# A change to a kernel

A Trainium2 kernel in Tile. Each change is traced through the code before it is run; then its result is given, and at the end why.

## The inputs

From the reference program:

~~~python
D_MODEL = 1024
BATCH = 1
SEQ = 256
DEPTH = 2
HEAD_DIM = 64
POOL_WIDTH = D_MODEL // 4
POOL_WINDOWS = (2, 4, 8, 16)
N_POOL_GROUPS = len(POOL_WINDOWS)
POOL_GROUP_DIM = POOL_WIDTH // N_POOL_GROUPS
CONV_WIDTH = (3 * D_MODEL) // 8
CONV_KERNEL = 31
SGU_WIDTH = D_MODEL - POOL_WIDTH - CONV_WIDTH
SGU_HEADS = SGU_WIDTH // HEAD_DIM
CHUNK = 128
D_MIX = POOL_WIDTH + CONV_WIDTH + SGU_WIDTH
D_IN = POOL_WIDTH + 2 * CONV_WIDTH + 2 * SGU_WIDTH
D_FF = ((8 * D_MODEL // 3 + 127) // 128) * 128
N_EXPERTS = 8
TOP_K = 2
D_FF_EXPERT = 7 * D_MODEL // 2
N_MOD = 6
EPS = 1e-6
CTX_LEN = 256
GRID_W = 64
HG_WIDTH = D_MODEL // 2
HG_DIM = 128
HG_HEADS = HG_WIDTH // HG_DIM
CHUNK_2 = 64
DA_WIDTH = D_MODEL // 4
DA_HEADS = 4
DA_V = DA_WIDTH // DA_HEADS
DA_QK = DA_V // 2
DA_QK_WIDTH = DA_HEADS * 2 * DA_QK
Q_BLOCK = 128
ROPE_THETA = 10000.0
ROPE_AXIS_DIM = DA_QK // 2
FT_WIDTH = D_MODEL // 4
FT_GROUPS = 4
MIX_WIDTH = HG_WIDTH + DA_WIDTH + FT_WIDTH
def setup_inputs(seed=0):
    out = dict(first_inputs(seed))
    for name, value in second_inputs(seed + 1).items():
        if name != "x":
            out[name + "_2"] = value
    return out
def setup_inputs(seed=0):
    import zlib
    import numpy as np
    out = dict(_drawn_inputs(seed))
    spreads = {}
    factors = {'conv_b': 5.903,
     'conv_ln_b': 4.011,
     'router_b': 4.011,
     'norm_g_2': 3.037,
     'hg_lb_logits_2': 8.0,
     'hg_onorm_2': 8.0,
     'da_subln_2': 8.0}
    for name, (base, spread) in spreads.items():
        noise = np.random.default_rng([zlib.crc32(name.encode()), seed]).standard_normal(out[name].shape)
        drawn = base * np.exp(spread * noise) if base else spread * noise
        out[name] = __import__('jax').numpy.asarray(drawn.astype(out[name].dtype))
    for name, factor in factors.items():
        out[name] = (out[name] * factor).astype(out[name].dtype)
    return out
~~~

## The kernel

This version passes the check below. Parts that the changes do not touch are left out, as marked.

~~~python
import math
from contextlib import ExitStack
import numpy as np
import concourse.bass as bass
import concourse.tile as tile
from concourse import mybir
F32 = mybir.dt.float32
F32R = mybir.dt.float32r
I32 = mybir.dt.int32
U8 = mybir.dt.uint8
AF = mybir.ActivationFunctionType
ALU = mybir.AluOpType
AX = mybir.AxisListType
P = 128
D = 1024
T = 256
DEPTH = 2
EPS = 1e-6
CONV_K = 31
HALO = CONV_K // 2
KO = [0, 1, 5, 6, 7, 2, 3, 4]
KO2 = [6, 7, 4, 5, 0, 1, 2, 3]
LEVELS = [64, 32, 16, 8, 4, 2, 1]
N_EXP = 8
LB_LAYER = 1
W_BUFS, H_BUFS, S_BUFS = (4, 4), (4, 3), (12, 21, 6, 8)
K_BUFS, G_BUFS, M_BUFS, A_BUFS, T_BUFS = (4, 3), (3, 3), (8, 5), (2, 2), (2, 1, 1)
PP_SPEC = []
for _l in range(2):
    PP_SPEC += [(f"gm{_l}", 8), (f"gf{_l}", 8), (f"psc{_l}", 2), (f"cw{_l}", 93), (f"cb{_l}", 3),
                (f"clg{_l}", 3), (f"clb{_l}", 3), (f"sb{_l}", 6), (f"g0_{_l}", 8), (f"g2_{_l}", 8),
                (f"ab{_l}", 32), (f"mb{_l}", 32)]
PP_SPEC += [("c", 8), ("c2", 16), ("rw", 64)]
PP_OFF = {}
_o = 0
for _n, _w in PP_SPEC:
    PP_OFF[_n] = (_o, _w)
    _o += _w
PP_W = _o
CC_SPEC = [("ident", 128), ("ones", 128), ("tri", 128), ("iota", 128), ("rev8", 8), ("psum", 3), ("pick1", 4), ("pick2", 8)]
CC_OFF = {}
_o = 0
for _n, _w in CC_SPEC:
    CC_OFF[_n] = (_o, _w)
    _o += _w
CC_W = _o
LATE = mybir.DependencyInfo(mybir.DependencyClass.Sync, mybir.DependencyReason.DATA)
class Mods:
    pass
class Res:
    def __init__(self, w, h, a, aw, e, sc, t, s, st, sa, sb, k, g, m):
        self.w, self.h, self.a, self.aw, self.e, self.sc, self.t = w, h, a, aw, e, sc, t
        self.s, self.st, self.sa, self.sb, self.k, self.g, self.m = s, st, sa, sb, k, g, m
        self.sl = st
        self.i = {}
    def turn(self, kind):
        pools = getattr(self, kind)
        i = self.i.get(kind, 0)
        self.i[kind] = i + 1
        return pools[i % len(pools)]
class Task:
    def __init__(self, b, gen, res, key):
        self.b, self.gen, self.res, self.key, self.at = b, gen, res, key, None
    def step(self, n=1):
        for _ in range(n):
            self.b.use(self.res, self.key)
            self.at = next(self.gen, "end")
        return self.at
    def run(self, label="end"):
        while self.at != label and self.step() != label:
            pass
class Builder:
    def __init__(self, tc, A, out, es, taps=None):
        self.tc, self.nc, self.A, self.out = tc, tc.nc, A, out
        self.taps = taps or {}
        E = es.enter_context
        def pool(name, bufs, **kw):
            return E(tc.tile_pool(name=name, bufs=bufs, **kw))
# ... lines 79 to 99 left out
        self.R = self.R0
# ... lines 101 to 104 left out
    def use(self, res, key):
        if self.key is not None:
            self.prio[self.key] = self.tc.cur_priority
        self.R, self.key = res, key
        self.tc.cur_priority = self.prio[key]
    def tile(self, pool, cols, dt=F32):
        self.n += 1
        return pool.tile([P, cols], dt, tag=pool.name, name=f"{pool.name}t{self.n}")
    @staticmethod
    def shaped(v, shape):
        v = v[:, :int(np.prod(shape))]
        if len(shape) == 2:
            v = v.rearrange("p (a b) -> p a b", a=shape[0])
        elif len(shape) == 3:
            v = v.rearrange("p (a b c) -> p a b c", a=shape[0], b=shape[1])
        return v
    def s2(self, *shape, dt=F32, pool=None):
        return self.shaped(self.tile(pool or self.R.s, 512, dt), shape)
    def st(self, *shape, dt=F32):
        return self.s2(*shape, dt=dt, pool=self.R.st)
    def sa(self, *shape, dt=F32):
        return self.s2(*shape, dt=dt, pool=self.R.sa)
    def sb(self, *shape, dt=F32):
        return self.s2(*shape, dt=dt, pool=self.R.sb)
    def k2(self, *shape):
        return self.s2(*shape, pool=self.R.k)
    def g1(self, w=256, dt=F32):
        return self.tile(self.R.g, 256, dt)[:, :w]
    def m1(self, w, dt=F32):
        return self.tile(self.R.m, 16, dt)[:, :w]
    def acc(self, *shape, kind="a"):
        return self.shaped(self.tile(self.R.turn(kind), 512), shape)
    def tp(self, *shape):
        return self.shaped(self.tile(self.R.turn("t"), 512), shape)
    ms = tp
    def dram(self, rows, cols=512):
        self.n += 1
        return self.dp.tile([rows, cols], F32, tag=f"dt{self.n}", name=f"dt{self.n}")
    def pp(self, name):
        o, w = PP_OFF[name]
        return self.ppt[:, o:o + w]
    def cc(self, name):
        o, w = CC_OFF[name]
        return self.cct[:, o:o + w]
    def tap(self, name, ap):
        if name in self.taps:
            self.nc.sync.dma_start(self.taps[name], ap)
    def tapx(self, name, xs):
        for t in range(2):
            for n in range(2):
                self.tap(f"{name}_{t}_{n}", xs[t][n])
    def wtile(self):
        return self.tile(self.R.turn("w"), 1024)
    def wload(self, dram):
        kt, n = dram.shape[1], dram.shape[2]
        v = self.wtile()[:, :kt * n].rearrange("p (k n) -> p k n", k=kt)
        self.nc.sync.dma_start(v, dram)
        return v
    def htile(self):
        return self.tile(self.R.turn("h"), 1024, F32R)
    def wparts(self, dram):
        kt, n = dram.shape[1], dram.shape[2]
        st = max(1, 1024 // n)
        for k0 in range(0, kt, st):
            ks = min(st, kt - k0)
            src = self.wload(dram[:, k0:k0 + ks])
            h, l = (self.shaped(self.htile(), (ks, n)) for _ in range(2))
            self.split(h, l, src)
            yield k0, ks, h, l
    def mm3(self, ps, lh, ll, rh, rl, first, last, start=None):
        mm = self.nc.tensor.matmul
        before = self.mark
        skip = start is not None
        i = mm(ps, lh, rh, start=start if skip else first, stop=False, skip_group_check=skip)
        if first:
            self.mark = i
            if start is False:
                self.tc.add_manual_dep(i.ins, before.ins.name, LATE, reason="order of the starts in a bank")
        mm(ps, lh, rl, start=False, stop=False, skip_group_check=skip)
        mm(ps, ll, rh, start=False, stop=last, skip_group_check=skip)
    def late(self, dma):
        self.tc.add_manual_dep(dma.ins, self.mark.ins.name, LATE, reason="buffers of loads that could go far ahead")
    def half_rsqrt(self, h, w):
        V = self.nc.vector
        j = self.m1(w, I32)
        V.tensor_scalar(j, h.bitcast(I32), -0.5, float(0x5F3759DF - 0x400000 - 2 ** 31), op0=ALU.mult, op1=ALU.add)
        y = j.bitcast(F32)
        for _ in range(3):
            t, z = self.m1(w), self.m1(w)
            V.tensor_tensor(t, y, y, op=ALU.mult)
            V.tensor_tensor(t, t, h, op=ALU.mult)
            V.scalar_tensor_tensor(z, t, 1.5, y, op0=ALU.subtract, op1=ALU.mult)
            y = z
        return y
    def rsqrt(self, x, w, n):
        h = self.m1(w)
        self.nc.vector.tensor_scalar(h, x, 0.5 / n, 0.5 * EPS, op0=ALU.mult, op1=ALU.add)
        return self.half_rsqrt(h, w)
    def sumsq(self, x, out):
        j = self.st(512)
        self.nc.scalar.activation(j, x, AF.Square, scale=math.sqrt(0.5 / D), accum_out=out)
    def rstd(self, ss):
        h = self.m1(2)
        self.nc.vector.scalar_tensor_tensor(h, ss[:, 0], 0.5 * EPS, ss[:, 1], op0=ALU.add, op1=ALU.add)
        return self.half_rsqrt(h, 2)
    def rstd_rows(self, xs):
        ss = self.m1(4).rearrange("p (n t) -> p n t", n=2)
        for t in range(2):
            for n in range(2):
                self.sumsq(xs[t][n], ss[:, n, t:t + 1])
        return self.rstd(ss)
    def split(self, out_h, out_l, src):
        self.nc.scalar.copy(out_h, src)
        self.nc.vector.tensor_sub(out_l, src, out_h)
    def xnorm(self, xs, pool=None):
        r = self.rstd_rows(xs)
        xn = [[None, None], [None, None]]
        for t in range(2):
            for n in range(2):
                y = self.s2(512, pool=pool or self.R.st)
                if n == 0:
                    self.nc.vector.tensor_scalar(y, xs[t][n], r[:, t:t + 1], None, op0=ALU.mult)
                else:
                    self.nc.scalar.activation(y, xs[t][n], AF.Copy, scale=r[:, t:t + 1])
                xn[t][n] = y
        return xn
    def affine_f32(self, ps, kp, Aff, Bff, pool=None):
        hf = self.s2(2, ps.shape[2], pool=pool or self.R.st)
        for q in range(2):
            k = 2 * kp + q
            if q == 0:
                self.nc.vector.tensor_scalar(hf[:, q], ps[:, q], Aff[:, k:k + 1], Bff[:, k:k + 1],
                                             op0=ALU.mult, op1=ALU.add)
            else:
                self.nc.scalar.activation(hf[:, q], ps[:, q], AF.Identity, scale=Aff[:, k:k + 1],
                                          bias=Bff[:, k:k + 1])
        return hf
    def affine_split(self, ps, kp, Aff, Bff, pool=None):
        hf = self.affine_f32(ps, kp, Aff, Bff)
        w = ps.shape[2]
        hh, hl = self.s2(2, w, dt=F32R, pool=pool), self.s2(2, w, dt=F32R, pool=pool)
        self.split(hh, hl, hf)
        return hh, hl
    def norm_affine(self, xs, Aff, Bff):
        xn = self.xnorm(xs)
        idn = self.cc("ident")
        H = []
# ... lines 252 to 260 left out
    def Hk(self, H, k, sl=slice(0, 256)):
        hh, hl = H[k // 2]
        return hh[:, k % 2, sl], hl[:, k % 2, sl]
    def conds(self):
        self.ct = self.cp.tile([P, 8, 32], F32, name="conds")
        self.nc.vector.memset(self.ct, 0.0)
        for name, o, n in (("c2", 0, 2), ("c", 2, 1)):
            self.nc.scalar.activation(self.ct[:, :, o:o + n], self.pp(name).rearrange("p (k c) -> p k c", k=8), AF.Silu)
    def new_mods(self, ncond, bias):
        m = Mods()
        m.nc = ncond
        m.psum = self.cc("psum")[:, 0:2] if ncond == 2 else self.cc("psum")[:, 2:3]
        m.pick = self.cc(f"pick{ncond}")
        m.bias = self.pp(bias).rearrange("p (a k) -> p a k", a=4)
        self.n += 1
        m.pp = self.cp.tile([P, 4, 8, ncond], F32, name=f"modpp{self.n}")
        m.gates = {}
        return m
    def gemv_step(self, m, c, A, name, l, grow):
        b, r = divmod(c, 6)
        if r < 4:
            self.shift_scale(m, b, r, A[f"{name}_s"][l, b, r])
        else:
            self.gate_row(m, b, r - 4, A[f"{name}_g"][l, b, r - 4], A[f"{name}_b"][l:l + 1], grow)
    def shift_scale(self, m, b, q, w_dram):
        nc, nr = self.nc, m.nc
        ps = self.acc(128)
# ... lines 288 to 301 left out
    def gate_row(self, m, b, half, w_dram, b_dram, grow):
        nc, nr = self.nc, m.nc
        V = nc.vector
        mi = 3 * b + 2
        ps = self.acc(512)
# ... lines 307 to 314 left out
        ps = self.tp(512)
# ... lines 316 to 326 left out
    def affine(self, m, which, i, gname):
        self.n += 1
        a = self.cp.tile([P, 8], F32, name=f"aff{self.n}")
        self.nc.vector.scalar_tensor_tensor(a, m.pp[:, 2 * which + 1, :, i], 1.0, self.pp(gname),
                                            op0=ALU.add, op1=ALU.mult)
        b = self.cp.tile([P, 8], F32, name=f"bff{self.n}")
        self.nc.vector.tensor_copy(b, m.pp[:, 2 * which, :, i])
        return a, b
    def proj(self, *a):
        for _ in self.proj_parts(*a):
            pass
    def proj_parts(self, H, w, n, evac, kind="a"):
        ps = [self.acc(n, kind=kind) for _ in range(2)]
        for pc in range(2):
            for k0, ks, h, l in self.wparts(w[:, pc * 4:pc * 4 + 4]):
                for t in range(2):
                    for j in range(ks):
                        k = pc * 4 + k0 + j
                        lh, ll = self.Hk(H, k, slice(t * 128, t * 128 + 128))
                        self.mm3(ps[t], lh, ll, h[:, j], l[:, j], k == 0, k == 7)
                yield
        for t in range(2):
            evac(t, ps[t])
    def glu_evac(self, ps, w=256):
        sg = self.g1()
        self.nc.scalar.activation(sg, ps[:, :256], AF.Silu)
        a = self.g1()
        self.nc.vector.tensor_mul(a, ps[:, 256:], sg)
        return a
    def ffn(self, H, gu, dn, nu, part, size=2):
        idn = self.cc("ident")
        act = {}
        secs = [range(u, min(nu, u + size)) for u in range(0, nu, size)]
        nsec = len(secs)
        def unit(u):
            ps = [self.acc(2, 256, kind="aw") for _ in range(2)]
            for pc in range(2):
                for k0, ks, h, l in self.wparts(gu[u][:, pc * 4:pc * 4 + 4]):
# ... lines 365 to 377 left out
        def down(si, n):
            sec = secs[si]
            ka, kb = 2 * sec[0], 2 * sec[-1] + 2
            ps = [self.acc(512, kind="aw") for _ in range(2)]
            for k1 in range(ka, kb, 4):
                for k0, ks, h, l in self.wparts(dn[n, :, k1:min(kb, k1 + 4)]):
# ... lines 384 to 398 left out
    def wout(self, M, w, korder, done):
# ... lines 400 to 407 left out
        for n in range(2):
            ps = [self.acc(512, kind="aw") for t in range(2)]
            for pc in range(2):
                for k0, ks, h, l in self.wparts(w[n, :, pc * 4:pc * 4 + 4]):
                    for t in range(2):
                        for j in range(ks):
                            i = pc * 4 + k0 + j
                            lh, ll = (x[:, t * 128:t * 128 + 128] for x in M[korder[i]])
                            self.mm3(ps[t], lh, ll, h[:, j], l[:, j], i == 0, i == 7)
            done(n, ps)
            yield
    def add_gated(self, xs, t, n, ps, G):
        V = self.nc.vector
        y = self.st(512)
        V.tensor_mul(y, ps, G)
        V.tensor_add(xs[t][n], y, xs[t][n])
    def mixer1(self, l, H, M):
        nc, A = self.nc, self.A
        V, S, idn = nc.vector, nc.scalar, self.cc("ident")
        mix = {}
        glu, gt = [], []
        for i in range(3):
            g = self.sa(288)
            nc.gpsimd.memset(g[:, 0:HALO], 0.0)
            nc.gpsimd.memset(g[:, HALO + T:2 * HALO + T], 0.0)
            gt.append(g)
        wa = A["win_a"][l]
        pool_a = []
        for i in range(4):
            ps = [self.acc(256) for _ in range(2)]
            for k0, ks, h, lw in self.wparts(wa[i]):
                for half in range(2):
                    for j in range(ks):
                        k = k0 + j
                        sl = slice(half * 128, half * 128 + 128)
                        if i < 3:
                            rh, rl = self.Hk(H, k)
                            self.mm3(ps[half], h[:, j, sl], lw[:, j, sl], rh, rl, k == 0, k == 7)
                        else:
                            lh, ll = self.Hk(H, k, sl)
                            self.mm3(ps[half], lh, ll, h[:, j], lw[:, j], k == 0, k == 7)
            if i < 3:
                sg = self.g1()
                S.activation(sg, ps[1], AF.Sigmoid)
                V.tensor_mul(gt[i][:, HALO:HALO + T], ps[0], sg)
            else:
                for t in range(2):
                    a = self.s2(256)
                    S.copy(a, ps[t])
                    pool_a.append(a)
            if i % 2:
                yield
            if i == 3:
                self.pooling(l, pool_a, mix)
        lng, lnb = self.k2(384), self.k2(384)
        nc.gpsimd.dma_start(lng, A["sgu_ln_g"][l:l + 1].to_broadcast([P, 384]))
        nc.gpsimd.dma_start(lnb, A["sgu_ln_b"][l:l + 1].to_broadcast([P, 384]))
        wb = A["win_b"][l]
        vln, us = [], []
        def v_evac(t, ps):
            st, mv = self.m1(6), self.m1(2)
            V.bn_stats(st, ps)
            V.bn_aggr(mv, st)
            r = self.rsqrt(mv[:, 1:2], 1, 1)
            x = self.s2(384)
            V.tensor_scalar(x, ps, mv[:, 0:1], r, op0=ALU.subtract, op1=ALU.mult)
            V.tensor_mul(x, x, lng)
            V.tensor_add(x, x, lnb)
            vln.append(x)
        def u_evac(t, ps):
            x = self.sa(384)
            S.copy(x, ps)
            us.append(x)
# ... lines 481 to 485 left out
        for j in range(2):
            nc.gpsimd.dma_start(sw[j], A["sgu_wT"][l, :, 3 * j:3 * j + 3])
        outc = []
        for t in range(2):
# ... lines 490 to 493 left out
            o = self.s2(384)
            sb = self.pp(f"sb{l}")
            for h in range(6):
                sl = slice(h * 64, h * 64 + 64)
                V.scalar_tensor_tensor(o[:, sl], pg[:, sl], sb[:, h:h + 1], us[t][:, sl], op0=ALU.add, op1=ALU.mult)
            outc.append(o)
        for c0, cn in ((0, 2), (2, 1)):
            ps = self.tp(cn, 256)
            for q in range(cn):
                for t in range(2):
                    nc.tensor.transpose(ps[:, q, t * 128:t * 128 + 128], outc[t][:, (c0 + q) * 128:(c0 + q + 1) * 128], idn)
            f = self.s2(cn, 256)
            S.copy(f, ps)
            for q in range(cn):
                mix[5 + c0 + q] = f
        yield
        cw, cb = self.pp(f"cw{l}"), self.pp(f"cb{l}")
        ys = []
        for i in range(3):
            y = self.g1()
            V.tensor_scalar(y, gt[i][:, 0:T], cw[:, i * 31:i * 31 + 1], cb[:, i:i + 1], op0=ALU.mult, op1=ALU.add)
            for j in range(1, CONV_K):
                V.scalar_tensor_tensor(y, gt[i][:, j:j + T], cw[:, i * 31 + j:i * 31 + j + 1], y,
                                       op0=ALU.mult, op1=ALU.add)
            ys.append(y)
        pt = [self.tp(384) for _ in range(2)]
        yn = []
        for t in range(2):
            for i in range(3):
                nc.tensor.transpose(pt[t][:, i * 128:i * 128 + 128], ys[i][:, t * 128:t * 128 + 128], idn)
            st, mv = self.m1(6), self.m1(2)
            V.bn_stats(st, pt[t])
            V.bn_aggr(mv, st)
            r = self.rsqrt(mv[:, 1:2], 1, 1)
            x = self.s2(384)
            V.tensor_scalar(x, pt[t], mv[:, 0:1], r, op0=ALU.subtract, op1=ALU.mult)
            yn.append(x)
        lg, lb = self.pp(f"clg{l}"), self.pp(f"clb{l}")
        for c0, cn in ((0, 2), (2, 1)):
            ps = self.tp(cn, 256)
            f = self.s2(cn, 256)
            for q in range(cn):
                i = c0 + q
                for t in range(2):
                    nc.tensor.transpose(ps[:, q, t * 128:t * 128 + 128], yn[t][:, i * 128:i * 128 + 128], idn)
                S.activation(f[:, q], ps[:, q], AF.Silu, bias=lb[:, i:i + 1], scale=lg[:, i:i + 1])
            ch, cl = self.s2(cn, 256, dt=F32R), self.s2(cn, 256, dt=F32R)
            self.split(ch, cl, f)
            for q in range(cn):
                mix[2 + c0 + q] = (ch[:, q], cl[:, q])
        M.update(mix)
        yield
    def pooling(self, l, pool_a, mix):
        nc, A = self.nc, self.A
        bands = [self.wload(A["bands"][:, t]) for t in range(2)]
        pw = self.k2(256)
        nc.gpsimd.dma_start(pw, A["pool_w"][l])
        psc = self.pp(f"psc{l}")
        o = self.s2(2, 256)
        for g2 in range(2):
            pd = self.tp(256)
            for gg in range(2):
                g = 2 * g2 + gg
                for t in range(2):
                    nc.tensor.matmul(pd[gg * 64:gg * 64 + 64], pool_a[t][:, g * 64:g * 64 + 64],
                                     bands[t][:, g], start=t == 0, stop=t == 1)
            df = self.g1()
            nc.scalar.copy(df, pd)
            po = self.tp(256)
            nc.tensor.matmul(po, pw[:, g2 * 128:g2 * 128 + 128], df, start=True, stop=True)
            nc.scalar.activation(o[:, g2], po, AF.Copy, scale=psc[:, g2:g2 + 1])
            mix[g2] = o
    def block1_mix(self, xs, m, l):
        a, b = self.affine(m, 0, 0, f"gm{l}")
        H = self.norm_affine(xs, a, b)
        self.M1 = M = {}
        yield
        yield from self.mixer1(l, H, M)
    def block1_out(self, xs, m, l):
        M = self.M1
        def done(n, ps):
            G = self.gate_bc(m, 2, 0, n)
            for t in range(2):
                self.add_gated(xs, t, n, ps[t], G)
        yield from self.wout(M, self.A["wout"][l], KO, done)
    def block1_ffn(self, xs, m):
        a, b = self.affine(m, 1, 0, "gf0")
        H = self.norm_affine(xs, a, b)
        yield
        G = [self.gate_bc(m, 5, 0, n) for n in range(2)]
        def part(si, nsec, t, n, ps):
            self.add_gated(xs, t, n, ps, G[n])
        yield from self.ffn(H, self.A["fgu"], self.A["fdn"], 11, part)
    def moe(self, xs, m):
        nc, A = self.nc, self.A
        Aff, Bff = self.affine(m, 1, 0, "gf1")
        V, S, idn, ones = nc.vector, nc.scalar, self.cc("ident"), self.cc("ones")
        xn = self.xnorm(xs, self.xpools[0])
        keep = []
        for kp in range(4):
# ... lines 594 to 599 left out
            keep.append(self.affine_f32(ps, kp, Aff, Bff, self.xpools[0]))
        rw = self.pp("rw").rearrange("p (k e) -> p k e", k=8)
        rb = self.m1(8)
        nc.gpsimd.dma_start(rb, A["router_b"][0:1].to_broadcast([P, 8]))
        lg = self.m1(16).rearrange("p (t e) -> p t e", t=2)
        for t in range(2):
# ... lines 606 to 609 left out
        def m28():
            return self.m1(16).rearrange("p (t e) -> p t e", t=2)
        def bc8(a):
            return a[:, :, None].to_broadcast([P, 2, 8])
        rev = self.cc("rev8")[:, None, :].to_broadcast([P, 2, 8])
        def top(v):
            mx = self.m1(2)
            V.tensor_reduce(mx, v, AX.X, ALU.max)
            c = m28()
            V.tensor_tensor(c, v, bc8(mx), op=ALU.is_ge)
            V.tensor_tensor(c, c, rev, op=ALU.mult)
            r = self.m1(2)
            V.tensor_reduce(r, c, AX.X, ALU.max)
            oh = m28()
            V.tensor_tensor(oh, rev, bc8(r), op=ALU.is_equal)
            return mx, oh
        m1_, oh1 = top(lg)
        l2 = m28()
        V.scalar_tensor_tensor(l2, oh1, -3.0e38, lg, op0=ALU.mult, op1=ALU.add)
        m2_, oh2 = top(l2)
        d = self.m1(2)
# ... lines 631 to 633 left out
        w1, w2 = self.m1(2), self.m1(2)
        V.tensor_scalar(w1, e2, 1.0, None, op0=ALU.add)
        V.reciprocal(w1, w1)
        V.tensor_mul(w2, e2, w1)
        cp = self.cp
        cw = cp.tile([P, 2, 8], F32, name="cw")
        sel = cp.tile([P, 2, 8], F32, name="sel")
        pos = cp.tile([P, 2, 8], F32, name="pos")
        t1 = m28()
        V.tensor_tensor(t1, oh1, bc8(w1), op=ALU.mult)
        V.tensor_tensor(cw, oh2, bc8(w2), op=ALU.mult)
        V.tensor_add(cw, cw, t1)
        V.tensor_add(sel, oh1, oh2)
        tri = self.cc("tri")
# ... lines 648 to 653 left out
        V.tensor_scalar(pos, pos, 1.0, None, op0=ALU.subtract)
        ps = self.ms(8)
# ... lines 656 to 659 left out
        cnt = cp.tile([P, 1], I32, name="cnt")
# ... lines 661 to 667 left out
        pos2 = cp.tile([P, 2, 8], F32, name="pos2")
        V.tensor_scalar(pos2, pos, 128.0, None, op0=ALU.subtract)
# ... lines 670 to 676 left out
        for n in range(2):
            G = self.gate_bc(m, 5, 0, n)
# ... lines 679 to 681 left out
    def overflow(self, xn, Aff, Bff, pos, cw, y):
        nc, A = self.nc, self.A
        V, S, idn, iota = nc.vector, nc.scalar, self.cc("ident"), self.cc("iota")
        for e in range(8):
# ... lines 686 to 690 left out
            Xh, Xl = (self.shaped(self.tile(self.R.turn("w"), 1024, F32R), (8, 128)) for _ in range(2))
# ... lines 692 to 729 left out
    def scatter(self, pn, ws, yh, yl, DT, y, n):
        nc = self.nc
        nc.scalar.activation(yh, pn, AF.Copy, scale=ws)
        nc.vector.scalar_tensor_tensor(yl, pn, ws, yh, op0=ALU.mult, op1=ALU.subtract)
        for t in range(2):
            ps = self.ms(512)
            nc.tensor.matmul(ps, DT(t), yh, start=True, stop=False)
            nc.tensor.matmul(ps, DT(t), yl, start=False, stop=True)
            nc.vector.tensor_add(y[t][n], ps, y[t][n])
    def experts(self, xn, Aff, Bff, pos, cw, y):
        nc, A = self.nc, self.A
        V, S, idn = nc.vector, nc.scalar, self.cc("ident")
        iota = self.cc("iota")
        def gather(pr):
# ... lines 744 to 748 left out
            X = []
# ... lines 750 to 761 left out
            DT = self.s2(2, 256, dt=F32R)
# ... lines 763 to 797 left out
            def down(p):
                if not pn:
                    pn.extend(self.acc(512, kind="aw") for _ in range(2))
                ah, al = act[p]
                for k1 in (0, 2):
                    for q, _, h, l in self.wparts(A["mdn"][e, :, 4 * p + k1:4 * p + k1 + 2]):
                        k = k1 + q
                        for n in range(2):
                            ns = slice(n * 512, n * 512 + 512)
                            self.mm3(pn[n], ah[:, k], al[:, k], h[:, 0, ns], l[:, 0, ns],
                                     p == 0 and k == 0, p == 6 and k == 3)
# ... lines 809 to 825 left out
    def setup(self):
        nc, A, cp = self.nc, self.A, self.cp
        self.ppt = cp.tile([P, PP_W], F32, name="ppt")
        nc.scalar.dma_start(self.ppt, A["ppk"])
        self.cct = cp.tile([P, CC_W], F32, name="cct")
        nc.scalar.dma_start(self.cct, A["ccst"])
        self.maskt = cp.tile([P, 7, P], U8, name="maskt")
        self.levt = cp.tile([P, 2, 9 * P], F32R, name="levt")
    def load_x(self, dram, late=False):
        xs = []
        for t in range(2):
            r = []
            for n in range(2):
                x = self.s2(512, pool=self.xp)
                i = self.nc.sync.dma_start(x, dram[t * 128:t * 128 + 128, n * 512:n * 512 + 512])
                if late:
                    self.late(i)
                r.append(x)
            xs.append(r)
        return xs
    def gemv_layer(self, *a):
        for c in range(12):
            self.gemv_step(a[0], c, *a[1:])
            yield
# ... lines 850 to 858 left out
        def task(gen, res, key="lead"):
            return Task(self, gen, res, key)
        def grow(l):
            def f(mi, half):
                i = 1 if mi == 2 else 3
                return A["norm_g"][l, i:i + 1, half * 512:half * 512 + 512]
            return f
# ... lines 866 to 873 left out
    def plan(self, xs, m, m2, sh, task, G0, G1, G2, G3):
        R0, R1, RM, RL = self.R0, self.R1, self.RM, self.RL
        def weave(t, *others, label="end"):
            while t.at != label and t.step() != label:
                for o, n in others:
                    o.step(n)
# ... lines 880 to 886 left out
        B = task(self.ctx_stream(m2, sh), R1, "fill")
# ... lines 888 to 913 left out
        C = task(self.ctx_keys(m2, sh), R1)
# ... lines 915 to 922 left out
    def first_end(self, xs):
        nc, V = self.nc, self.nc.vector
        r = self.rstd_rows(xs)
        for n in range(2):
            g = self.k2(512)
            nc.gpsimd.dma_start(g, self.A["final_g"][0:1, n * 512:n * 512 + 512].to_broadcast([P, 512]))
            for t in range(2):
                V.scalar_tensor_tensor(xs[t][n], xs[t][n], r[:, t:t + 1], g, op0=ALU.mult, op1=ALU.mult)
    def levels_setup(self):
        nc, A = self.nc, self.A
        w = self.wtile()[:, :7 * P].rearrange("p (a b) -> p a b", a=7)
        nc.sync.dma_start(w, A["masks"])
        nc.vector.tensor_copy(self.maskt, w)
        for d in range(2):
            for c in (slice(0, 5 * P), slice(5 * P, 9 * P)):
                w = self.wtile()[:, :c.stop - c.start]
                nc.sync.dma_start(w, A["levels"][:, d, c])
                nc.scalar.copy(self.levt[:, d, c], w)
    def ctx_stream(self, m2, sh):
        xc = self.load_x(self.A["ctx"])
        yield from self.stream2(xc, m2[0], 0, 1, sh[0], "ctx")
    def ctx_keys(self, m2, sh):
        a, b = self.affine(m2[1], 0, 1, "g0_1")
        H = self.norm_affine(self.xc, a, b)
        yield
        yield from self.mixer2(1, H, sh[1], None, "keys")
    def lat_stream(self, xs, m, l, sh):
        yield from self.stream2(xs, m, l, 0, sh, "lat")
    def gate_bc(self, m, mi, i, half):
        g = self.s2(512)
        self.late(self.nc.gpsimd.dma_start(g, m.gates[mi, half][i:i + 1].to_broadcast([P, 512])))
        return g
    def add_norm_gated(self, xs, yg, ss):
        r = self.rstd(ss)
        for t in range(2):
            for n in range(2):
                self.nc.vector.scalar_tensor_tensor(xs[t][n], yg[t][n], r[:, t:t + 1], xs[t][n], op0=ALU.mult, op1=ALU.add)
    def stream2(self, xs, m, l, i, shared, kind):
        A = self.A
        a, b = self.affine(m, 0, i, f"g0_{l}")
        H = self.norm_affine(xs, a, b)
        M = {}
# ... lines 965 to 970 left out
        def gated(t, n, y, G):
            self.sumsq(y, ss[:, n, t:t + 1])
            yg[t][n] = self.st(512)
            self.nc.vector.tensor_mul(yg[t][n], y, G)
        def done(n, ps):
            G = self.gate_bc(m, 2, i, n)
            for t in range(2):
                gated(t, n, ps[t], G)
            if n == 1:
                if kind == "ctx":
                    res[0] = self.xc = self.load_x(A["ctx"], late=True)
                self.add_norm_gated(res[0], yg, ss)
# ... lines 983 to 986 left out
        H = self.norm_affine(xs, a, b)
        ss = self.m1(4).rearrange("p (n t) -> p n t", n=2)
        ys = [[None, None], [None, None]]
        G = {}
        def part(si, nsec, t, n, ps):
            if si == 0:
                ys[t][n] = self.s2(512)
                self.nc.scalar.copy(ys[t][n], ps)
            else:
                self.nc.vector.tensor_add(ys[t][n], ps, ys[t][n])
            if si == nsec - 1:
                if t == 0:
                    G[n] = self.gate_bc(m, 5, i, n)
                gated(t, n, ys[t][n], G[n])
# ... lines 1001 to 1003 left out
    def transpose4(self, src, n, w=128):
        ps = self.tp(n, 128)
        for q in range(n):
            self.nc.tensor.transpose(ps[:w, q], src[:, q * w:q * w + w], self.cc("ident"))
        return ps
    def lower_bounds(self):
        nc = self.nc
        V, S = nc.vector, nc.scalar
# ... lines 1012 to 1015 left out
        V.tensor_tensor(mx, a0, a1, op=ALU.max)
# ... lines 1017 to 1027 left out
    def mixer2(self, l, H, sh, M, kind):
        nc, A = self.nc, self.A
        V, S, idn = nc.vector, nc.scalar, self.cc("ident")
# ... lines 1031 to 1035 left out
        def chunk(c, evac):
            self.proj(H, w2[c], 512, evac)
# ... lines 1038 to 1044 left out
        def rot(o, ps, t):
            if not lat:
                S.copy(o, ps)
                return
            cs, sn = rope[t][:, 0:256], rope[t][:, 256:512]
            b = self.g1()
            V.tensor_mul(o, ps, cs)
            pv, bv, sv = (x.rearrange("p (g b e) -> p g b e", b=2, e=8) for x in (ps, b, sn))
            for i in range(2):
                V.tensor_mul(bv[:, :, i], pv[:, :, 1 - i], sv[:, :, i])
            V.tensor_add(o, o, b)
        def ev0(t, ps):
            x = self.s2(512)
            rot(x[:, 0:256], ps[:, 0:256], t)
            S.copy(x[:, 256:512], ps[:, 256:512])
            dq.append(x[:, 0:256])
            us.append(x[:, 256:512])
        def ev1(t, ps):
            x = self.s2(512)
            rot(x[:, 0:256], ps[:, 0:256], t)
            S.copy(x[:, 256:512], ps[:, 256:512])
            dk.append(x[:, 0:256])
            dv.append(x[:, 256:512])
        qT, v, gn = [], [], []
        def ev_q(t, ps):
            x = self.st(512)
            S.activation(x, ps, AF.Silu)
            pq = self.transpose4(x, 4)
            y = self.s2(4, 128)
            S.copy(y, pq)
            qT.append(y)
        def ev_v(t, ps):
            x = self.s2(512)
            S.copy(x, ps)
            v.append(x)
        def ev_g(t, ps):
            if t == 0:
                on.append(self.k2(128))
                nc.gpsimd.dma_start(on[0], A["onorm"][l:l + 1].to_broadcast([P, 128]))
            x = self.s2(4, 128)
            S.activation(x, ps.rearrange("p (a b) -> p a b", a=4), AF.Silu)
            V.tensor_mul(x, x, on[0][:, None, :].to_broadcast([P, 4, 128]))
            gn.append(x)
# ... lines 1088 to 1122 left out
        KT = []
# ... lines 1124 to 1157 left out
        def attention():
            vals = keys()
            qd = self.sb(2, 256)
            for t in range(2):
                ps = self.transpose4(dq[t], 2)
                S.copy(qd[:, :, t * 128:t * 128 + 128], ps)
            del dq[:], dk[:]
            return self.diff_attn(l, qd, KT, vals, M, 512 if lat else 256, lam_init)
# ... lines 1166 to 1172 left out
            def dense():
                for c, ev in ((3, ev_v), (4, ev_g)):
                    yield from self.proj_parts(H, w2[c], 512, ev)
                self.fourier(us, M)
                yield
# ... lines 1178 to 1213 left out
    def pat(self, d, i, n=1):
        return self.levt[:, d, i * P:(i + n) * P]
# ... lines 1216 to 1224 left out
                nc.tensor.matmul(ps, self.cc("ones"), lf[near], start=False, stop=True)
# ... lines 1226 to 1229 left out
        ps = self.tp(4, 128)
# ... lines 1231 to 1238 left out
    def rec_levels(self, lf, qT, kT, lat):
        nc = self.nc
        V, S = nc.vector, nc.scalar
        Sd, Lx, Rx, edge = [None, None], [None, None], [None, None], [None, None]
        for t in range(2):
# ... lines 1244 to 1264 left out
            for g in range(2):
                i0 = 0 if g == 0 else 4 + t
                names = LEVELS[:4] if g == 0 else ([0] + LEVELS[4:] if t == 0 else LEVELS[4:] + [0])
                E = []
# ... lines 1269 to 1282 left out
                for li, hb in enumerate(names):
                    L, R = self.st(4, 128), self.st(4, 128)
# ... lines 1285 to 1291 left out
                    def half(x, b):
                        return x.rearrange("p a (n b h) -> p a n b h", b=2, h=hb)[:, :, :, b]
# ... lines 1294 to 1311 left out
    def rec_out(self, qT, v, gn, sh, M, lat, parts):
        nc = self.nc
        V, S = nc.vector, nc.scalar
# ... lines 1315 to 1356 left out
        yield
    def transposed(self, ys, p0):
        ps = self.tp(2, 256)
        for q in range(2):
            for t in range(2):
                y = ys[t]
                src = y[:, p0 + q] if len(y.shape) == 3 else y[:, (p0 + q) * 128:(p0 + q + 1) * 128]
                self.nc.tensor.transpose(ps[:, q, t * 128:t * 128 + 128], src, self.cc("ident"))
        return ps
    def fourier(self, us, M):
# ... lines 1367 to 1374 left out
        ys = []
# ... lines 1376 to 1384 left out
        for c in range(2):
            for i in range(2):
                nc.tensor.matmul(po[:, c], d64[:, i], ys[c][:, i], start=i == 0, stop=i == 1)
        o = self.s2(2, 256)
        nc.scalar.copy(o, po)
        M[6] = M[7] = o
    def diff_attn(self, l, qd, KT, vals, M, nk, lam_init):
        nc, A = self.nc, self.A
        V, S = nc.vector, nc.scalar
        sc = 32 ** -0.5
        lv = self.k2(128)
        nc.gpsimd.dma_start(lv, A["lam"][l:l + 1].to_broadcast([P, 128]))
        sn = self.k2(64)
        nc.gpsimd.dma_start(sn, A["subln"][l:l + 1].to_broadcast([P, 64]))
        pr = self.g1(64)
        for j in range(2):
            V.tensor_mul(pr[:, j * 32:j * 32 + 32], lv[:, j * 64:j * 64 + 32], lv[:, j * 64 + 32:j * 64 + 64])
        dots = self.m1(2)
        V.tensor_reduce(dots, pr.rearrange("p (a b) -> p a b", a=2), AX.X, ALU.add)
        S.activation(dots, dots, AF.Exp)
        lam = self.m1(1)
        V.tensor_sub(lam, dots[:, 0:1], dots[:, 1:2])
        V.tensor_scalar(lam, lam, lam_init, None, op0=ALU.add)
        V.tensor_scalar(sn, sn, 1.0 - lam_init, None, op0=ALU.mult)
        nkt = nk // 128
        ys = []
        for qt in range(2):
            y = self.g1()
            for h in range(4):
                ps_, sums = [], self.m1(2)
                for mm_ in range(2):
                    hm = h * 2 + mm_
                    g, pb = hm // 4, 32 * (hm % 4)
                    ps = self.acc(nk, kind="sc")
                    nc.tensor.matmul(ps, qd[pb:pb + 32, g, qt * 128:qt * 128 + 128],
                                     KT[g][pb:pb + 32, 0:nk], start=True, stop=True)
                    mx = self.m1(1)
                    V.tensor_reduce(mx, ps, AX.X, ALU.max)
                    V.tensor_scalar(mx, mx, -sc, None, op0=ALU.mult)
                    p = self.sa(nk)
                    S.activation(p, ps, AF.Exp, scale=sc, bias=mx, accum_out=sums[:, mm_:mm_ + 1])
                    ps_.append(p)
                r = self.m1(2)
                V.reciprocal(r, sums)
                V.tensor_mul(r[:, 1:2], r[:, 1:2], lam)
                V.tensor_scalar(ps_[1], ps_[1], r[:, 1:2], None, op0=ALU.mult)
                V.scalar_tensor_tensor(ps_[0], ps_[0], r[:, 0:1], ps_[1], op0=ALU.mult, op1=ALU.subtract)
                pw = self.transpose4(ps_[0], nkt)
                wT = self.sa(nkt, 128)
# ... lines 1434 to 1439 left out
                yield
            sq = self.g1()
            S.activation(sq, y, AF.Square)
            ss = self.m1(4)
            V.tensor_reduce(ss, sq.rearrange("p (a b) -> p a b", a=4), AX.X, ALU.add)
            r = self.rsqrt(ss, 4, 64)
            for h in range(4):
                hs = slice(h * 64, h * 64 + 64)
                V.scalar_tensor_tensor(y[:, hs], y[:, hs], r[:, h:h + 1], sn, op0=ALU.mult, op1=ALU.mult)
            ys.append(y)
        ps = self.transposed(ys, 0)
        o = self.s2(2, 256)
        S.copy(o, ps)
        M[4] = M[5] = o
        yield
def _kchunks(w, n):
    C = w.shape[1] // n
    return np.ascontiguousarray(w.reshape(8, P, C, n).transpose(2, 1, 0, 3))
def _level_patterns():
    s, t = np.arange(P)[:, None], np.arange(P)[None, :]
    f, b = [], []
    for h in LEVELS:
        m = (t // (2 * h)) * 2 * h + h
        right = t % (2 * h) >= h
        f.append(np.where(right, (s >= m) & (s <= t), (s > t) & (s < m)))
        b.append(np.where(right, (s >= m) & (s < t), (s >= t) & (s < m)))
    fx0, fx1 = s > t, s <= t
    bx0, bx1 = s >= t, s < t
    out = [f[0:4] + [fx0] + f[4:] + [fx1], b[0:4] + [bx0] + b[4:] + [bx1]]
    return np.ascontiguousarray(np.array(out, np.float32).transpose(2, 0, 1, 3).reshape(P, 2, 9 * P))
def _constants():
    c = {}
    cc = np.zeros((P, CC_W), np.float32)
    def put(name, a):
        o, w = CC_OFF[name]
        cc[:, o:o + w] = a
    put("ident", np.eye(P))
    put("ones", 1.0)
    put("tri", np.triu(np.ones((P, P)), 1))
    put("iota", np.arange(P)[None, :])
    put("rev8", 8 - np.arange(8)[None, :])
    e = np.eye(P).reshape(P, 4, 32)
    put("psum", e.sum(1)[:, :3])
    put("pick1", e[:, :, 2])
    put("pick2", e[:, :, :2].reshape(P, 8))
    c["ccst"] = cc
    c["levels"] = _level_patterns()
    masks = np.zeros((P, 7, P), np.float32)
    i = np.arange(P)
    for j, h in enumerate(LEVELS):
        masks[:, j] = (i[:, None] // (2 * h) == i // (2 * h)) & (i[:, None] // h != i // h)
    c["masks"] = masks
    tt = np.arange(T)
    ang = 2 * np.pi * (np.outer(tt, tt) % T) / T
    c["dft"] = np.ascontiguousarray(np.concatenate([np.cos(ang), np.sin(ang)], 1)).astype(np.float32)
    cc64 = np.arange(64)
    a64 = 2 * np.pi * (np.outer(cc64, cc64) % 64) / 64
    bd = np.zeros((P, 2, P))
    for o in (0, 64):
        bd[o:o + 64, 0, o:o + 64] = np.cos(a64) / 128.0
        bd[o:o + 64, 1, o:o + 64] = -np.sin(a64) / 128.0
    c["dft64"] = bd.astype(np.float32)
    inv = 1.0 / (np.float32(10000.0) ** (np.arange(0, 16, 2, dtype=np.float32) / np.float32(16)))
    rc = np.stack([tt // 64, tt % 64], -1).astype(np.float32)[:, :, None] * inv.astype(np.float32)
    cos, sin = np.cos(rc), np.sin(rc)
    ct = np.stack([cos, cos], 2).reshape(T, 32)
    st = np.stack([-sin, sin], 2).reshape(T, 32)
    c["rope"] = np.ascontiguousarray(np.concatenate([np.tile(ct, (1, 8)), np.tile(st, (1, 8))], 1)).astype(np.float32)
    bands = np.zeros((4, T, T))
    for g, w in enumerate((2, 4, 8, 16)):
        for t in range(T):
            lo, hi = max(0, t - w // 2), min(T, t + w // 2)
            bands[g, lo:hi, t] = 1.0 / (hi - lo)
            bands[g, t, t] -= 1.0
    c["bands"] = np.ascontiguousarray(bands.reshape(4, 2, P, T).transpose(2, 1, 0, 3)).astype(np.float32)
    return c
def _layouts(inp):
    a = {}
    f = {k: np.asarray(v) for k, v in inp.items()}
    a["x"] = np.ascontiguousarray(f["x"][0])
    ppk = np.zeros((P, PP_W), np.float32)
    def put(name, arr):
        o, w = PP_OFF[name]
        ppk[:, o:o + w] = arr
    def cols(v, k):
        return v.reshape(k, P).T
    for l in range(2):
        put(f"gm{l}", cols(f["mix_norm_g"][l], 8))
        put(f"gf{l}", cols(f["ffn_norm_g"][l], 8))
        put(f"psc{l}", cols(f["pool_scale"][l], 2))
        put(f"cw{l}", f["conv_w"][l].reshape(31, 3, P).transpose(2, 1, 0).reshape(P, 93))
        put(f"cb{l}", cols(f["conv_b"][l], 3))
        put(f"clg{l}", cols(f["conv_ln_g"][l], 3))
        put(f"clb{l}", cols(f["conv_ln_b"][l], 3))
        put(f"sb{l}", f["sgu_b"][l].T)
        put(f"g0_{l}", cols(f["norm_g_2"][l, 0], 8))
        put(f"g2_{l}", cols(f["norm_g_2"][l, 2], 8))
        shift_scale = [0, 1, 3, 4]
        put(f"ab{l}", cols(f["ada_b"][l].reshape(6, D)[shift_scale].reshape(-1), 32))
        put(f"mb{l}", cols(f["b_mod_2"][l].reshape(6, D)[shift_scale].reshape(-1), 32))
    put("c", cols(f["c"][0], 8))
    put("c2", np.stack([cols(f["c_2"][0], 8), cols(f["c_ctx_2"], 8)], -1).reshape(P, 16))
    put("rw", f["router_w"][0].reshape(8, P, 8).transpose(1, 0, 2).reshape(P, 64))
    a["ppk"] = ppk
    for name, w in (("ada", f["ada_w"]), ("mod", f["w_mod_2"])):
        w6 = w.reshape(2, 8, P, 2, 6, 4, P)
        a[f"{name}_s"] = np.ascontiguousarray(w6[:, :, :, :, :4].transpose(0, 3, 5, 2, 1, 4, 6)).reshape(2, 2, 4, P, 8, 512)
        wg = w6[:, :, :, :, 4:].reshape(2, 8, P, 2, 2, 2, 256)
        a[f"{name}_g"] = np.ascontiguousarray(wg.transpose(0, 3, 4, 5, 2, 1, 6))
    a["ada_b"] = f["ada_b"]
# ... lines 1550 to 1555 left out
    a["win_a"] = np.stack([_kchunks(wi[l][:, ca], 256) for l in range(2)])
    cb = list(range(1408, 1792)) + list(range(1024, 1408))
    a["win_b"] = np.stack([_kchunks(wi[l][:, cb], 384) for l in range(2)])
    wo = f["w_out"].reshape(2, 8, P, 2, 512)[:, KO]
    a["wout"] = np.ascontiguousarray(wo.transpose(0, 3, 2, 1, 4))
    a["sgu_ln_g"], a["sgu_ln_b"] = f["sgu_ln_g"], f["sgu_ln_b"]
    a["sgu_wT"] = np.ascontiguousarray(f["sgu_w"].transpose(0, 3, 1, 2))
    pw = np.zeros((2, P, 256), np.float32)
    for g in range(4):
        o = 64 * (g % 2)
        pw[:, o:o + 64, (g // 2) * 128 + o:(g // 2) * 128 + o + 64] = f["pool_w"][:, g]
    a["pool_w"] = pw
    def gu(wg, wu, n):
        return np.ascontiguousarray(np.concatenate([_kchunks(wg, 256), _kchunks(wu, 256)], axis=-1))
    def dn(wd):
        kt = wd.shape[0] // P
        return np.ascontiguousarray(wd.reshape(kt, P, 2, 512).transpose(2, 1, 0, 3))
    a["fgu"] = gu(f["ffn_w_gate"][0], f["ffn_w_up"][0], 11)
    a["fdn"] = dn(f["ffn_w_down"][0])
    a["mgu"] = np.stack([gu(f["moe_w_gate"][0, e], f["moe_w_up"][0, e], 14) for e in range(8)])
    a["mdn"] = np.ascontiguousarray(f["moe_w_down"][0].reshape(8, 28, P, D).transpose(0, 2, 1, 3))
    a["router_b"] = f["router_b"]
    a["final_g"] = f["final_norm_g"].reshape(1, D)
    a["ctx"] = np.ascontiguousarray(f["ctx_2"][0])
    a["mod_b"] = f["b_mod_2"]
# ... lines 1581 to 1584 left out
    a["win2"] = np.stack([_kchunks(w2[l][:, order], 512) for l in range(2)])
    wo2 = f["w_out_2"].reshape(2, 8, P, 2, 512)[:, KO2]
    a["wout2"] = np.ascontiguousarray(wo2.transpose(0, 3, 2, 1, 4))
    a["f2gu"] = np.stack([gu(f["w_ffn_in_2"][l][:, :2816], f["w_ffn_in_2"][l][:, 2816:], 11) for l in range(2)])
    a["f2dn"] = np.stack([dn(f["w_ffn_out_2"][l]) for l in range(2)])
    a["lbl"] = np.ascontiguousarray(f["hg_lb_logits_2"])
    a["onorm"] = f["hg_onorm_2"]
    a["lam"] = f["da_lambda_2"].reshape(2, 128)
    a["subln"] = f["da_subln_2"]
    a.update(_constants())
    return a
def _program(nc, shapes, taps=()):
    A = {}
    for name, (shape, dt) in shapes.items():
        A[name] = nc.dram_tensor(f"in_{name}_dram", shape, mybir.dt.from_np(dt), kind="ExternalInput").ap()
    out = nc.dram_tensor("out_0_dram", (T, D), F32, kind="ExternalOutput").ap()
    tp = {n: nc.dram_tensor(f"tap_{n}", s, F32, kind="ExternalOutput").ap() for n, s in taps}
    with tile.TileContext(nc, schedule_with_timeline_sim=True) as tc:
        with ExitStack() as es:
            b = Builder(tc, A, out, es, tp)
            b.build()
    return A
def kernel(**inputs):
    import concourse.bacc as bacc
    from concourse.bass_utils import run_bass_kernel_spmd as run
    a = _layouts(inputs)
    nc = bacc.Bacc("TRN2", target_bir_lowering=False, num_devices=1)
    _program(nc, {k: (v.shape, v.dtype) for k, v in a.items()})
    r = run(nc, [{f"in_{k}_dram": v for k, v in a.items()}], core_ids=[0])
    return r.results[0]["out_0_dram"].reshape(1, T, D)
~~~

## The check

Each version is built for the chip and then run in the instruction-level simulator with its race detector on. The run must end, and the outputs must be finite and agree with the reference within bounds. A version can fail by a data race, a semaphore race, a deadlock, NaN or inf, wrong values, a read of memory that it has not written, or a refusal by the build. The simulator fills memory that was never written with NaN and refuses most reads of bytes that still belong to an earlier tile. Tile gives a tile its slot at its first write; tiles of one tag take their slots in the order in which the code first writes them, while other ready work may be reordered; a deadlock over slots is found when the kernel is built.

## Change 1, to the kernel above

~~~diff
--- before.py
+++ after.py
@@ -27,7 +27,7 @@
 K_BUFS, G_BUFS, M_BUFS, A_BUFS, T_BUFS = (4, 3), (3, 3), (8, 5), (2, 2), (2, 1, 1)
 PP_SPEC = []
 for _l in range(2):
-    PP_SPEC += [(f"gm{_l}", 8), (f"gf{_l}", 8), (f"psc{_l}", 2), (f"cw{_l}", 93), (f"cb{_l}", 3),
+    PP_SPEC += [(f"gm{_l}", 8), (f"gf{_l}", 8), (f"psc{_l}", 2), (f"cw{_l}", 96), (f"cb{_l}", 3),
                 (f"clg{_l}", 3), (f"clb{_l}", 3), (f"sb{_l}", 6), (f"g0_{_l}", 8), (f"g2_{_l}", 8),
                 (f"ab{_l}", 32), (f"mb{_l}", 32)]
 PP_SPEC += [("c", 8), ("c2", 16), ("rw", 64)]
@@ -37,7 +37,7 @@
     PP_OFF[_n] = (_o, _w)
     _o += _w
 PP_W = _o
-CC_SPEC = [("ident", 128), ("ones", 128), ("tri", 128), ("iota", 128), ("rev8", 8), ("psum", 3), ("pick1", 4), ("pick2", 8)]
+CC_SPEC = [("ident", 128), ("ones", 128), ("tri", 128), ("iota", 128), ("rev8", 8), ("psum", 32), ("pick1", 4), ("pick2", 8)]
 CC_OFF = {}
 _o = 0
 for _n, _w in CC_SPEC:
@@ -425,11 +425,12 @@
         nc, A = self.nc, self.A
         V, S, idn = nc.vector, nc.scalar, self.cc("ident")
         mix = {}
-        glu, gt = [], []
+        gt = []
+        glu = self.dram(384, 288)
         for i in range(3):
             g = self.sa(288)
             nc.gpsimd.memset(g[:, 0:HALO], 0.0)
-            nc.gpsimd.memset(g[:, HALO + T:2 * HALO + T], 0.0)
+            nc.gpsimd.memset(g[:, HALO + T:288], 0.0)
             gt.append(g)
         wa = A["win_a"][l]
         pool_a = []
@@ -450,6 +451,7 @@
                 sg = self.g1()
                 S.activation(sg, ps[1], AF.Sigmoid)
                 V.tensor_mul(gt[i][:, HALO:HALO + T], ps[0], sg)
+                nc.gpsimd.dma_start(glu[i * 128:i * 128 + 128], gt[i])
             else:
                 for t in range(2):
                     a = self.s2(256)
@@ -507,15 +509,7 @@
             for q in range(cn):
                 mix[5 + c0 + q] = f
         yield
-        cw, cb = self.pp(f"cw{l}"), self.pp(f"cb{l}")
-        ys = []
-        for i in range(3):
-            y = self.g1()
-            V.tensor_scalar(y, gt[i][:, 0:T], cw[:, i * 31:i * 31 + 1], cb[:, i:i + 1], op0=ALU.mult, op1=ALU.add)
-            for j in range(1, CONV_K):
-                V.scalar_tensor_tensor(y, gt[i][:, j:j + T], cw[:, i * 31 + j:i * 31 + j + 1], y,
-                                       op0=ALU.mult, op1=ALU.add)
-            ys.append(y)
+        ys = self.conv(l, glu)
         pt = [self.tp(384) for _ in range(2)]
         yn = []
         for t in range(2):
@@ -543,6 +537,32 @@
                 mix[2 + c0 + q] = (ch[:, q], cl[:, q])
         M.update(mix)
         yield
+    def conv(self, l, glu):
+        nc = self.nc
+        cw = self.pp(f"cw{l}").rearrange("p (q s) -> p q s", q=12)
+        cb = self.pp(f"cb{l}")
+        eye = self.cc("psum")[:, None, :].to_broadcast([P, 24, 32])
+        pa, pb = self.acc(2, 256), self.acc(256)
+        ps = [pa[:, 0], pa[:, 1], pb]
+        for q0 in range(0, 12, 3):
+            dg = self.tile(self.R.turn("h"), 1024)[:, :768].rearrange("p (a m) -> p a m", a=24)
+            f = cw[:, q0:q0 + 3].rearrange("p q s -> p (q s)")
+            nc.gpsimd.tensor_tensor(dg, eye, f[:, :, None].to_broadcast([P, 24, 32]), op=ALU.mult)
+            x = self.wtile()[:, :3 * (T + 7)].rearrange("p (q t) -> p q t", q=3)
+            for r in range(4):
+                nc.sync.dma_start(x[32 * r:32 * r + 32], glu[32 * q0:32 * q0 + 96, 8 * r:8 * r + T + 7]
+                                  .rearrange("(q c) t -> c q t", q=3))
+            for t in range(8):
+                for q in range(3):
+                    i, j = divmod(q0 + q, 4)
+                    nc.tensor.matmul(ps[i][32 * j:32 * j + 32], dg[:, 8 * q + t], x[:, q, t:t + T],
+                                     start=t == 0, stop=t == 7)
+        ys = []
+        for i in range(3):
+            y = self.g1()
+            nc.scalar.activation(y, ps[i], AF.Identity, bias=cb[:, i:i + 1])
+            ys.append(y)
+        return ys
     def pooling(self, l, pool_a, mix):
         nc, A = self.nc, self.A
         bands = [self.wload(A["bands"][:, t]) for t in range(2)]
@@ -1479,7 +1499,7 @@
     put("iota", np.arange(P)[None, :])
     put("rev8", 8 - np.arange(8)[None, :])
     e = np.eye(P).reshape(P, 4, 32)
-    put("psum", e.sum(1)[:, :3])
+    put("psum", e.sum(1))
     put("pick1", e[:, :, 2])
     put("pick2", e[:, :, :2].reshape(P, 8))
     c["ccst"] = cc
@@ -1527,7 +1547,8 @@
         put(f"gm{l}", cols(f["mix_norm_g"][l], 8))
         put(f"gf{l}", cols(f["ffn_norm_g"][l], 8))
         put(f"psc{l}", cols(f["pool_scale"][l], 2))
-        put(f"cw{l}", f["conv_w"][l].reshape(31, 3, P).transpose(2, 1, 0).reshape(P, 93))
+        taps = np.concatenate([f["conv_w"][l], np.zeros((1, 384), np.float32)]).reshape(4, 8, 12, 32)
+        put(f"cw{l}", taps.transpose(0, 3, 2, 1).reshape(P, 96))
         put(f"cb{l}", cols(f["conv_b"][l], 3))
         put(f"clg{l}", cols(f["conv_ln_g"][l], 3))
         put(f"clb{l}", cols(f["conv_ln_b"][l], 3))
~~~

### Trace

1. The diff, hunk by hunk.
 - `PP_SPEC`: `cw{l}` goes from 93 to 96 columns; every later offset and `PP_W` move.
 - `CC_SPEC`: `psum` goes from 3 to 32 columns; `CC_W` moves.
 - `mixer1`: `glu` becomes a DRAM tile [384, 288]; the second memset now ends at column 288.
 - `mixer1`: after each GLU product, `gt[i]` is stored to rows 128i..128i+127 of `glu` from the gpsimd queue.
 - `mixer1`: the 31-tap Vector loop gives way to `self.conv(l, glu)`.
 - `conv`: two PSUM tiles of kind `a`, four `h` tiles (F32), four `w` tiles, 16 loads, 96 matmuls, 3 activations into `g` tiles.
 - `_constants`: `psum` holds all 32 columns. `_layouts`: `cw` is padded to 32 taps and rearranged.

2. Offsets and the shared constant. `PP_OFF` and `CC_OFF` are derived from the specs, and both `pp()` and `put` use them. `new_mods` still takes `self.cc("psum")[:, 0:2]` and `[:, 2:3]`; `e.sum(1)` keeps its first three columns, so those values are unchanged. Growth is 2·3·4 + 29·4 = 140 bytes per partition, which is small.

3. Weight layout. The padded taps, [32, 384], reshape to (4, 8, 12, 32) = [r, s, q, c], with tap 8r+s and channel 32q+c. `transpose(0, 3, 2, 1)` gives [r, c, q, s], so row 32r+c, column 8q+s holds that tap. `conv` views it as `"p (q s) -> p q s"`, q=12, s=8. This agrees. Tap 31 (r=3, s=7) is zero.

4. The diagonal. `e[p, a, m]` is 1 where p = 32a+m, so the sum over a is 1 where p mod 32 = m. `dg[p, 8q+s, m]` is therefore the weight where m = c and 0 elsewhere. Shapes: eye [P,24,32], `f` [P,24] broadcast to [P,24,32], `dg` 24·32 = 768 columns of a 1024 tile. All three operands of `nc.gpsimd.tensor_tensor` lie in SBUF, which the GpSimd engine can reach; none is in PSUM.

5. Is every byte of `glu` written before it is read? `gt[i]` has columns 0..14 from the first memset, 15..270 from the product, 271..287 from the second, which makes 288 in all. The store sends 128 rows per i, three stores covering 384 rows. Reads for r=3 cover columns 24..286 (T+7 = 263), inside 288. Rows for q0=9 are 288..383. The old memset end, 2·15+256 = 286, would have left columns 286 and 287 unwritten; the new end covers them. The store and loads run on different queues, and the Trainium skill's DMA page says queue order does not order dependent DMAs. `glu` is a tile of the DRAM pool, so Tile records the read after write and makes the load wait for the store's completion.

6. The load view. `glu[32*q0:32*q0+96, ...]` as `"(q c) t -> c q t"`, q=3, is [32,3,263]. The destination `x[32r:32r+32]` is the same shape in a 3·263 = 789-column view; partitions stay in dim 0. After four r, all 128 partitions are filled. Each matmul reads `x[:, q, t:t+256]`, at most column 262. No NaN fill is reached.

7. The arithmetic. Out row c, time u = sum over r, s of tap(8r+s) · glu[32(q0+q)+c, 8r+s+u]. The removed loop summed `gt[i][:, j:j+T]` times tap j. These are equal, with a zero 32nd tap on finite data. The bias moves to the Identity activation, `cb[:, i:i+1]`. Operands are F32 both sides, so no rounding to F32R occurs although `dg` shares the `h` tag.

8. Output placement. q0+q=0 gives (i, j) = (0, 0); 3 gives (0, 3); 4 gives (1, 0); 11 gives (2, 3). The output starts are 0, 32, 64 and 96, with M = 32 and N = 256, within one bank. The tensor-engine page allows column tiles at those starts.

9. Does a `start` destroy an open sum? `pa` is one bank holding i=0 and i=1. The PSUM page says a start clears bits for the whole bank on the written quadrants.
 - q0=0: quadrants 0, 1, 2 of `pa`, three interleaved groups in distinct quadrants, each independent.
 - q0=3: (0,3), (1,0), (1,1), again distinct. The start of (1,0) clears quadrant 0, where group (0,0) has already seen t=7; only bits go, data stays.
 - q0=6: (1,2), (1,3), then (2,0) in `pb`. q0=9: `pb` quadrants 1 to 3.

 In code order nothing open is cleared.

10. Could scheduling put the (1,0) start before (0,0) ends? The columns are disjoint, and `mm3` adds a manual edge for a comparable case. The q0=3 matmuls need `x` and `dg` issued after those of q0=0 on the same queues, and they have lower priority. Once the q0=0 operands are in, its 24 matmuls are ready first in priority order. A swap stays a residual risk, as does a group check that might look bank-wide.

11. PE against ScalarE on `pa`. The activation of `ps[0]` could meet matmuls of i=1 in the same bank. Tile serializes any same-bank pair of two engines within a tensor, and the activations follow all matmuls in the code. Two column tiles of PE may share a bank.

12. Slots. `pa` and `pb` are two live `a` tiles, as many as `proj_parts` holds. No other `a` tile is drawn between them and there is no yield in `conv`. `dg` and `x` are consumed per q0. `x` waits on stores of `gt`, whose producers used earlier `w` and `h` tiles, so no wait points backwards. `ys` takes three `g` tiles as before. `gt` now dies sooner in `sa`. Lines of `__init__` naming the pools are left out; nothing is inferred from them.

13. Weighing. No wrong index, unwritten byte or unordered pair was found. The riskiest new access is the start at (1,0) in a bank already holding (0,0); step 9's loop order, with (0,0) closed at t=7 of q0=0, closes it, subject to step 10. The forecast is a pass.

Verdict before the run: it passes the check (chance of passing: 71 in 100).

### Result

The version passed the check.

## Why change 1 passed

A near version read memory that it had not written, or went out of bounds:

~~~text
RuntimeError: Attempt to read data for sbuf tensor s2t788_3363 (id: 593) accessed memory that's partially uninitialized
~~~

From that version to this one:

~~~diff
--- before.py
+++ after.py
@@ -431,5 +431,5 @@
             g = self.sa(288)
             nc.gpsimd.memset(g[:, 0:HALO], 0.0)
-            nc.gpsimd.memset(g[:, HALO + T:2 * HALO + T], 0.0)
+            nc.gpsimd.memset(g[:, HALO + T:288], 0.0)
             gt.append(g)
         wa = A["win_a"][l]
~~~

The place most easily broken is the tail of each GLU tile. The old convolution read `gt[i][:, j:j + T]` with j at most 30, so columns 0 to 285, and a memset ending at `2 * HALO + T` = 286 was enough. The change adds `nc.gpsimd.dma_start(glu[i * 128:i * 128 + 128], gt[i])`, which reads the whole 288-column tile.

The line `nc.gpsimd.memset(g[:, HALO + T:288], 0.0)` fills columns 271 to 287. With the first memset (0 to 14) and the product (15 to 270), all 288 columns are written before the store. The loads in `conv` then reach column 24 + 262 = 286 for r = 3, which is also inside the written part.

The near version kept the shorter memset, so columns 286 and 287 were never written. The simulator refused with "accessed memory that's partially uninitialized" on an SBUF tensor, which fits the source of that store; the message prints no instruction, so the store is the likely reader. The deciding rule is the checker's: bytes never written may as a rule not be read by a DMA. Column 286 would meet only the zero 32nd tap, but a NaN fill times zero is still not zero.

On a chip. No chip run of this version is shown, and a pass in the simulator leaves that open.

The trace in hindsight. The forecast was right. Step 5 decided it: it counted 15 + 256 + 17 = 288 columns and named 286 and 287 as what the old end would miss. Step 10 left open whether the start at (1,0) could be scheduled before group (0,0) ends, and whether a group check looks bank-wide; the pass settles both for the build and simulator only. Its ordering by priority rested on a guess about the scheduler. Step 12 left the pools of `__init__` uncounted, and the build found room and no slot deadlock.

To carry over. When a change copies a whole tile that was formerly read by slices, recount the written columns against the full width, padding included.
